# A change to a kernel

A Trainium2 kernel in Tile. Each change is traced through the code before it is run; then its result is given, and at the end why.

## The inputs

From the reference program:

~~~python
D_MODEL = 1024
BATCH = 1
SEQ = 256
DEPTH = 2
HEAD_DIM = 64
MIX_WIDTH = D_MODEL
MOBA_HEADS = 6
MLSTM_HEADS = 4
SWA_Q_HEADS = 6
SWA_KV_HEADS = 2
MOBA_WIDTH = MOBA_HEADS * HEAD_DIM
MLSTM_WIDTH = MLSTM_HEADS * HEAD_DIM
SWA_Q_WIDTH = SWA_Q_HEADS * HEAD_DIM
SWA_KV_WIDTH = SWA_KV_HEADS * HEAD_DIM
MOBA_BLOCK = 256
MOBA_TOPK = 3
MOBA_Q_CHUNK = 64
MLSTM_CHUNK = 64
CONV_WIDTH = 4
SWA_WINDOW = 128
ROPE_THETA = 10000.0
D_FF = 4 * D_MODEL
NORM_EPS = 1e-6
IN_SPLITS = (MOBA_WIDTH, MOBA_WIDTH, MOBA_WIDTH, SWA_Q_WIDTH, SWA_KV_WIDTH, SWA_KV_WIDTH, 2 * MLSTM_WIDTH, MLSTM_WIDTH, MLSTM_WIDTH, MLSTM_HEADS, MLSTM_HEADS)
IN_WIDTH = sum(IN_SPLITS)
GRID_W = 64
CTX_LEN = 256
N_Q_HEADS = 8
N_KV_HEADS = 2
GQA_GROUP = N_Q_HEADS // N_KV_HEADS
ATTN_WIDTH = N_Q_HEADS * HEAD_DIM
KV_WIDTH = N_KV_HEADS * HEAD_DIM
CONV_GROUPS = 4
CONV_WIDTH_2 = CONV_GROUPS * 64
CONV_K = 3
FOURIER_GROUPS = 4
FOURIER_GROUP_DIM = 64
N_BRANCHES = 3
D_FF_2 = 4 * D_MODEL
Q_BLOCK = 128
def setup_inputs(seed=0):
    out = dict(first_inputs(seed))
    for name, value in second_inputs(seed + 1).items():
        if name != "x":
            out[name + "_2"] = value
    return out
def setup_inputs(seed=0):
    import zlib
    import numpy as np
    out = dict(_drawn_inputs(seed))
    spreads = {}
    factors = {'conv_b': 4.109,
     'igate_b': 41.654,
     'mlstm_norm': 4.577,
     'moba_q_norm': 8.0,
     'moba_k_norm': 8.0,
     'swa_q_norm': 8.0,
     'swa_k_norm': 8.0,
     'swa_sinks': 3.645,
     'ctx_2': 8.0,
     'c_ctx_2': 3.045,
     'b_mod_2': 4.688,
     'g_norm1_2': 4.441,
     'g_norm2_2': 3.526,
     'g_q_2': 8.0,
     'g_k_2': 8.0}
    for name, (base, spread) in spreads.items():
        noise = np.random.default_rng([zlib.crc32(name.encode()), seed]).standard_normal(out[name].shape)
        drawn = base * np.exp(spread * noise) if base else spread * noise
        out[name] = __import__('jax').numpy.asarray(drawn.astype(out[name].dtype))
    for name, factor in factors.items():
        out[name] = (out[name] * factor).astype(out[name].dtype)
    return out
~~~

## The kernel

This version passes the check below. Parts that the changes do not touch are left out, as marked.

~~~python
import math
from contextlib import ExitStack
import numpy as np
import concourse.bass as bass
import concourse.tile as tile
from concourse import mybir
from concourse.masks import make_identity
F32 = mybir.dt.float32
F32R = mybir.dt.float32r
BF16 = mybir.dt.bfloat16
I32 = mybir.dt.int32
AF = mybir.ActivationFunctionType
ALU = mybir.AluOpType
AX = mybir.AxisListType
PSUM = bass.MemoryType.PSUM
P = 128
D = 1024
KC = D // P
S = 256
DEPTH = 2
# ... lines 21 to 23 left out
UNIT = 1024
# ... lines 25 to 31 left out
def _const_table():
    f = np.float32
    parts, off = [], {}
# ... lines 35 to 60 left out
    row = np.repeat((np.arange(4, dtype=f)[:, None] * inv2).astype(f), 64, axis=0)
# ... lines 62 to 87 left out
def _small_inputs(inp):
# ... lines 89 to 106 left out
    rows, roff = [], {}
# ... lines 108 to 142 left out
class Build:
# ... lines 144 to 148 left out
        self.tiny = None
        self.woff = 0
        self.HB = None
# ... lines 152 to 162 left out
    def t(self, pool, shape, tag, dt=F32, bufs=None):
        if pool is self.tiny:
            tag = self.chain + tag
        kw = {} if bufs is None else {"bufs": bufs}
        return pool.tile(shape, dt, tag=tag, name=self.nm(tag), **kw)
# ... lines 168 to 188 left out
    def row(self, name, n):
        o = self.roff[name] - self.rbase
        return self.R[:, o:o + n]
# ... lines 192 to 194 left out
    def unit(self, key, l, k0, kn, cols):
# ... lines 196 to 199 left out
        cn = len(cols)
# ... lines 201 to 205 left out
        hi = self.t(pool, [P, UNIT], "whi", F32R, bufs=b)
        lo = self.t(pool, [P, UNIT], "wlo", F32R, bufs=b)
# ... lines 208 to 211 left out
        src = self.wflat[at:at + P * n].rearrange("(p n) -> p n", p=P)
# ... lines 213 to 221 left out
    def mm3(self, out, sh, sl, mh, ml, start, stop):
        mm = self.nc.tensor.matmul
        mm(out, sh, mh, start=start, stop=False)
        mm(out, sh, ml, start=False, stop=False)
        mm(out, sl, mh, start=False, stop=stop)
    def dense_T(self, out, units, mov, first=True, last=True):
        pairs = [(h[:, k, :], lo[:, k, :]) for h, lo in units for k in range(h.shape[1])]
        assert len(pairs) == len(mov)
        for i, ((wh, wl), (mh, ml)) in enumerate(zip(pairs, mov)):
            self.mm3(out, wh, wl, mh, ml, first and i == 0, last and i == len(mov) - 1)
# ... lines 232 to 234 left out
        for i, ((wh, wl), (sh, sl)) in enumerate(zip(pairs, stat)):
            self.mm3(out, sh, sl, wh, wl, i == 0, i == len(stat) - 1)
    def units_M(self, key, l, cols, kk):
        us, k0 = [], 0
# ... lines 239 to 243 left out
    def mmt(self, cols=512):
        return self.t(self.ps_mm, [P, 512], "mm")
    def split(self, hi, lo, src):
        self.nc.scalar.activation(hi, src, AF.Copy)
        self.nc.vector.tensor_sub(lo, src, hi.bitcast(F32))
# ... lines 249 to 254 left out
    def wk(self, dt=F32):
        pool, width, bufs = self.work
        return self.t(pool, [P, width], "wk", dt, bufs=bufs)
    def sumsq(self, c, parts, st):
        nc = self.nc
        q = slice(st * S, (st + 1) * S)
        tag = "acc" if c == 0 else ("sql" if c == KC - 1 else "sq")
        sq = self.t(self.gp, [P, S], tag, bufs=1 if tag == "sq" else 2)
        nc.scalar.activation(sq, self.X[c][:, q], AF.Square)
        if tag == "sq":
            nc.gpsimd.tensor_tensor(parts[0], parts[0], sq, ALU.add)
        else:
            parts.append(sq)
    def rstd(self, parts):
        nc = self.nc
        ps = self.t(self.ps_qt, [P, 2], "qt")
        for tb in range(2):
            for i, p in enumerate(parts):
                nc.tensor.matmul(ps[:, tb:tb + 1], p[:, tb * P:(tb + 1) * P], self.ones[:, 0:1],
                                 start=i == 0, stop=i == len(parts) - 1)
        v = self.t(self.tiny, [P, 2], "nv")
        nc.vector.tensor_scalar(v, ps, 1.0 / D, EPS, ALU.mult, ALU.add)
        rc = self.t(self.gp, [P, 2], "rcol", bufs=3)
        self.rpow = nc.gpsimd.tensor_tensor(rc, v, self.mhalf[:, 0:2], ALU.pow)
        pr = self.t(self.ps_qt, [P, S], "qt")
        for tb in range(2):
            nc.tensor.transpose(pr[:, tb * P:(tb + 1) * P], rc[:, tb:tb + 1].to_broadcast([P, P]), self.cst("ident"))
        return rc, pr
    def mod_setup(self, pool):
        nc = self.nc
        self.pm = pool
# ... lines 286 to 297 left out
    def mod_step_(self, l, j):
        nc = self.nc
        w = self.t(self.pm, [P, D], "modw", bufs=2)
        nc.sync.dma_start(w, self.wmod[l, j])
        for i in range(2):
            if i == 1 and l == 1 and j >= 16:
                continue
            junk = self.t(self.pm, [P, D], "modjunk", BF16, bufs=1)
            nc.vector.scalar_tensor_tensor(junk, w, 1.0, self.crow[i], ALU.mult, ALU.mult,
                                           accum_out=self.modc[l][i][:, j:j + 1])
        if j < 47:
            return
        for i in range(2):
            n_ = 16 if (i == 1 and l == 1) else 48
            m = self.modc[l][i]
            nc.vector.tensor_tensor(m[:, :n_], m[:, :n_], self.cols(f"bm_{l}", 0, n_), ALU.add)
            g = self.modg[l][i]
# ... lines 315 to 317 left out
                nc.vector.tensor_scalar(g[:, 16:24], m[:, 16:24], 0.5, None, ALU.mult)
    def rope_tab(self, gain, l, cc, ss):
        nc = self.nc
        ta = self.t(self.ph, [P, 2, 64], f"ra_{gain}", bufs=1)
        tb = self.t(self.ph, [P, 2, 64], f"rb_{gain}", bufs=1)
        g = self.row(f"{gain}_{l}", 64)
        gs = self.row(f"{gain}_s_{l}", 64)
        for dst, tab, r in ((ta, cc, g), (tb, ss, gs)):
# ... lines 326 to 332 stand in the diff
        nc.scalar.activation(sq[:, :W], ps, AF.Square)
        s = self.t(self.tiny, [P, 16], "qs")
        nc.vector.tensor_reduce(s[:, :H], sq[:, :W].rearrange("p (h d) -> p h d", h=H), AX.X, ALU.add)
        v = self.t(self.tiny, [P, 16], "rs_v")
        nc.vector.tensor_scalar(v[:, :H], s[:, :H], 1.0 / (64 * gscale * gscale) if r2 is None else r2, EPS / (gscale * gscale), ALU.mult, ALU.add)
        y = self.rsqrt(v[:, :H], H)
        if r is not None:
            y2 = self.t(self.tiny, [P, 16], "qs")
            nc.vector.tensor_scalar(y2[:, :H], y, r, None, ALU.mult)
            y = y2[:, :H]
        qn = self.wk()
        p3 = ps.rearrange("p (h d) -> p h d", h=H)
        q3 = qn[:, :W].rearrange("p (h d) -> p h d", h=H)
# ... lines 346 to 352 stand in the diff
        nc.gpsimd.tensor_tensor(o3, q3, ta[:, tb, None, :].to_broadcast([P, H, 64]), ALU.mult)
        t2 = self.wk()
# ... lines 355 to 363 stand in the diff
            ps = self.t(self.ps_qt, [P, 2, 2, P], "qt")
            for c in range(cn):
# ... lines 366 to 398 stand in the diff
        sme = self.t(self.tiny, [P, 2], "sme")
        for tb in range(2):
            nc.scalar.activation(pp[:, tb, :], ps[:, tb, :], AF.Exp, bias=nmx[:, tb:tb + 1], accum_out=sme[:, tb:tb + 1])
        ri = self.t(self.tiny, [P, 2], "ri")
        nc.vector.reciprocal(ri, sme)
        for tb in range(2):
            nc.scalar.activation(pp[:, tb, :], pp[:, tb, :], AF.Copy, scale=ri[:, tb:tb + 1])
        pt = self.t(self.ps_tp, [P, 2, 256], "tp")
        for kb in range(2):
            for tb in range(2):
                nc.tensor.transpose(pt[:, kb, tb * P:(tb + 1) * P], pp[:, tb, kb * P:(kb + 1) * P], self.cst("ident"))
        th = self.t(self.pt, [P, 2, 256], "pth", F32R, bufs=self.TB)
        tl = self.t(self.pt, [P, 2, 256], "ptl", F32R, bufs=self.TB)
        self.split(th, tl, pt)
        self.pv([v[j][:, vb + kb, :] for kb in range(2)], th, tl, j, yhi, ylo)
    def pv(self, v, th, tl, j, yhi, ylo):
        nc = self.nc
        py = self.t(self.ps_py, [P, 512], "py")[:, 0:S]
# ... lines 417 to 420 left out
        rows = slice(64 * j, 64 * j + 64)
        other = slice(64 - 64 * j, 128 - 64 * j)
        t = self.t(self.gp, [P, S], "nt", bufs=2)[rows, :]
        nc.scalar.activation(t, py[other, :], AF.Copy)
        nc.vector.tensor_tensor(t, py[rows, :], t, ALU.add)
        self.split(yhi[rows, :], ylo[rows, :], t)
    def attnA(self, q, Z, v, vc, j, yhi, ylo, mask, sink=None, pool=None):
        nc = self.nc
        blk = (slice(0, P), slice(P, 3 * P))
        ps = self.t(self.ps_sc, [P, 512], "sc")
# ... lines 431 to 435 left out
        for tb in range(2):
# ... lines 437 to 441 left out
        sme = self.t(self.tiny, [P, 2], "sme")
        for tb in range(2):
            nc.scalar.activation(pp[:, blk[tb]], pp[:, blk[tb]], AF.Exp, bias=nmx[:, tb:tb + 1], accum_out=sme[:, tb:tb + 1])
        if sink is not None:
            es = self.t(self.tiny, [P, 2], "es")
            nc.scalar.activation(es, nmx, AF.Exp, bias=sink)
            nc.vector.tensor_tensor(sme, sme, es, ALU.add)
        ri = self.t(self.tiny, [P, 2], "ri")
        nc.vector.reciprocal(ri, sme)
        for tb in range(2):
            nc.vector.tensor_scalar(pp[:, blk[tb]], pp[:, blk[tb]], ri[:, tb:tb + 1], None, ALU.mult)
        yield
        pt = self.t(self.ps_tp, [P, 512], "tp")
        for i in range(3):
            nc.tensor.transpose(pt[:, i * P:(i + 1) * P], pp[:, i * P:(i + 1) * P], self.cst("ident"))
        th = self.t(self.pt, [P, 384], "pth", bufs=self.TB)
        nc.scalar.activation(th, pt[:, 0:384], AF.Copy)
        yield
        py = self.t(pool or self.ps_py, [P, 512], "qt" if pool else "py")
        nc.tensor.matmul(py[:, 0:S], v[:, 0, vc:vc + P], th[:, 0:S], start=True, stop=False)
# ... lines 462 to 468 stand in the diff
        tl = self.t(self.pt, [P, 4, 256], "ptl", F32R, bufs=self.TB)
# ... lines 470 to 476 stand in the diff
            sme = self.t(self.tiny, [P, 2], "sme")
            nc.scalar.activation(pp, ps, AF.Exp, bias=nmx[:, 0:1], accum_out=sme[:, 0:1])
            ri = self.t(self.tiny, [P, 2], "ri")
            nc.vector.reciprocal(ri[:, 0:1], sme[:, 0:1])
            nc.scalar.activation(pp, pp, AF.Copy, scale=ri[:, 0:1])
            pt = self.t(self.ps_tp, [P, 4, P], "tp")
            for kb in range(4):
                nc.tensor.transpose(pt[:, kb, :], pp[:, kb * P:(kb + 1) * P], self.cst("ident"))
            self.split(th[:, :, ts_], tl[:, :, ts_], pt)
        self.pv([v[j][:, kb, :] for kb in range(4)], th, tl, j, yhi, ylo)
    def U(self):
        return (self.t(self.up, [P, 512], "uhi", F32R, bufs=8), self.t(self.up, [P, 512], "ulo", F32R, bufs=8))
    def Uc(self, n):
        us = [self.U() for _ in range(8 * n // 512)]
        per = 512 // n
        return [tuple(a[:, (c % per) * n:(c % per + 1) * n] for a in us[c // per]) for c in range(8)]
    def prepA(self, c, gname, l, acc):
        nc = self.nc
        self.sumsq(c, acc, 0)
        return self.splitA(c, gname, l)
    def splitA(self, c, gname, l):
        nc = self.nc
        hi = self.t(self.ph, [P, S], "hhi", F32R, bufs=8)
        lo = self.t(self.ph, [P, S], "hlo", F32R, bufs=8)
        g = self.col(f"{gname}_{l}", c)
# ... lines 502 to 504 left out
    def layerA(self, l, H, acc):
        nc = self.nc
        ident = self.cst("ident")
        stat = [[(h[:, tb * P:(tb + 1) * P], lo[:, tb * P:(tb + 1) * P]) for h, lo in H] for tb in range(2)]
        Y = [self.U() for _ in range(4)]
        ych = [(Y[c // 2][0][:, (c % 2) * S:(c % 2 + 1) * S], Y[c // 2][1][:, (c % 2) * S:(c % 2 + 1) * S]) for c in range(8)]
        def tokmajor(cols, kk):
            us = self.units_M("w_in", l, cols, kk)
# ... lines 513 to 518 left out
        def queries(cols, gain):
            nch = len(cols) // P
            qr = []
            for tb, ps in enumerate(tokmajor(cols, 2)):
                qr.append(self.qk_norm_rope(ps[:, :len(cols)], 2 * nch, tb, tabs[gain], r2q[:, tb:tb + 1], rc[:, tb:tb + 1], gscale=0.125))
            qt = [self.t(self.up, [P, 512], "ulo", bufs=8) for _ in range(2)]
            for c0 in range(0, nch, 2):
                cn = min(2, nch - c0)
# ... lines 527 to 538 left out
        def new_Z():
            z = self.t(self.up, [P, 512], "uhi", bufs=8)
            Z = [z[:, j * S:(j + 1) * S] for j in range(2)]
            nc.gpsimd.memset(Z[0][64:128, :], 0.0)
            nc.gpsimd.memset(Z[1][0:64, :], 0.0)
            return Z
        with self.tc.tile_pool(name=f"att{l}", bufs=1, reuse_waits="tile") as self.pt:
# ... lines 546 to 559 left out
            rc, pr = self.rstd(acc)
            rrow = self.t(self.ph, [P, S], "rrow", bufs=1)
            nc.scalar.activation(rrow, pr, AF.Copy)
            r2 = self.t(self.ph, [P, 2], "r2", bufs=2)
# ... lines 564 to 566 left out
            for i in range(4):
                ps = pq[i] if i < 2 else xqk(i)
                xp = self.t(self.pt, [P, S + 3], "xp", bufs=2)
# ... lines 570 to 579 left out
                else:
                    for j in range(2):
                        rows = slice(64 * j, 64 * j + 64)
# ... lines 583 to 638 left out
            with self.tc.issue_after(self.rpow.ins):
                tabs = {g: self.rope_tab(g, l, "cc", "ss") for g in ("moba_q_norm", "moba_k_norm", "swa_q_norm", "swa_k_norm")}
# ... lines 641 to 643 left out
            kr = []
# ... lines 645 to 678 left out
            for tb in range(2):
# ... lines 680 to 690 left out
                sq = self.s1()
# ... lines 692 to 699 left out
            for c in range(2):
# ... lines 701 to 704 left out
                yh, yl = ych[c]
# ... lines 706 to 712 left out
            kr = []
# ... lines 714 to 738 left out
            for c in range(3):
                for j in range(2):
                    hp = 2 * c + j
                    heads.append(self.attnA(qTs[c], Zs[j], sv, 0, j, *ych[5 + c], self.cst("mask_w"), sink[:, hp:hp + 1], self.ps_qt if j else None))
# ... lines 743 to 750 left out
        acc = []
        H = []
        for d in range(KC):
            if d < 6:
                po = pacc[d // 2][:, (d % 2) * S:(d % 2 + 1) * S]
            else:
                u = self.unit(wkey, l, 0, 8, np.arange(d * P, (d + 1) * P))
                po = self.mmt()[:, :S]
                self.dense_T(po, [u], ych)
            nc.vector.tensor_tensor(self.X[d][:, :S], self.X[d][:, :S], po, ALU.add)
            H.append(self.prepA(d, "ln2", l, acc))
        rc, pr = self.rstd(acc)
        rsq = self.t(self.ph, [P, S], "rsq", bufs=1)
        nc.scalar.activation(rsq, pr, AF.Square)
        self.mark(f"A{l}.mlp")
# ... lines 766 to 771 stand in the diff
            self.work = (pm, 512, 6)
            jobs = [(0, j) for j in range(24 * l, 24 * l + 24)]
            for g in range(2):
                us = []
                for f in range(16):
                    u = self.unit("w_up", l, 0, 8, np.arange((g * 16 + f) * P, (g * 16 + f + 1) * P))
                    if f % 2 == 0:
                        ps = self.mmt()
                        U = self.U()
                    self.dense_T(ps[:, (f % 2) * S:(f % 2 + 1) * S], [u], H)
                    if f % 2 == 1:
                        self.relu2(U, ps)
                        for q in range(2):
                            us.append((U[0][:, q * S:(q + 1) * S], U[1][:, q * S:(q + 1) * S]))
                        if f == 3 and g == 0:
                            with self.tc.issue_after(self.anchor.ins):
# ... lines 788 to 793 stand in the diff
                    self.dense_T(ps[:, :S], w, us)
                    tmp = self.wk()
                    nc.vector.tensor_tensor(tmp[:, :S], ps[:, :S], rsq, ALU.mult)
                    self.anchor = nc.vector.tensor_tensor(self.X[d][:, :S], self.X[d][:, :S], tmp[:, :S], ALU.add)
                    if g == 1:
                        if l + 1 < DEPTH:
# ... lines 800 to 845 stand in the diff
        self.load_rows(l, "b", "c")
        streams = [0] if last else [0, 1]
# ... lines 848 to 854 stand in the diff
        tk = self.rope_tab("g_k_2", l, "cc2", "ss2")
        if last:
            self.PB, self.TB = 3, 2
        Y = self.Uc(N)
# ... lines 859 to 876 stand in the diff
            def queries(us, tbs):
# ... lines 878 to 887 stand in the diff
                for i in range(2):
                    def proj(off):
                        u = self.unit("w_in_2", l, 0, 8, np.arange(off + i * P, off + (i + 1) * P))
                        ps = self.mmt()
                        self.dense_T(ps[:, :N], [u], Hn)
                        return ps
                    ps = proj(B_C)
                    c = self.wk()
                    nc.scalar.activation(c[:, :N], ps[:, :N], AF.Copy)
                    ps = proj(B_X)
                    up = self.t(self.pt, [P, 2, S + 2], "upad", bufs=1)
# ... lines 899 to 902 left out
                    y = self.wk()
# ... lines 904 to 908 left out
                    self.split(Y[i][0][:, :N], Y[i][1][:, :N], y[:, :N])
            def fourier():
                self.mark(f"B{l}.four")
                dft = self.cst("dft").rearrange("p (b n) -> p b n", b=2)
                for s in streams:
                    for c in range(2):
# ... lines 915 to 917 left out
                        ab = self.wk()
                        nc.scalar.activation(ab, ps, AF.Copy)
# ... lines 920 to 922 left out
                        q = slice(s * S, (s + 1) * S)
                        self.split(Y[2 + c][0][:, q], Y[2 + c][1][:, q], p2[:, :S])
            kv_cols, f_cols, q_cols = np.arange(B_K, B_K + 256), np.arange(B_F, B_F + 256), _head_cols(B_Q, GQA_PERM)
            U_ = lambda cols, kk: self.units_M("w_in_2", l, cols, kk)
            if last:
                q = queries(U_(q_cols, 2), [0, 1])
                four(U_(f_cols, 4), [0, 1])
                u = U_(kv_cols, 4)
                kv(u, [0, 1])
                kv(u, [2, 3])
                conv()
# ... lines 934 to 940 stand in the diff
                    kv(u1, t)
                    four(u2, t)
                u = U_(q_cols, 2)
                for st, t in ((1, [2, 3]), (0, [0, 1])):
                    self.chain = "p"
                    q = queries(u, t)
# ... lines 947 to 953 stand in the diff
            macc = [self.t(self.pt, [P, N], f"macc{d}", bufs=1) for d in range(KC)]
            def gate(b, d):
                u = self.unit("w_in_2", l, 0, 8, np.arange(B_G + b * D + d * P, B_G + b * D + (d + 1) * P))
                ps = self.mmt()
                self.dense_T(ps[:, :N], [u], Hn)
                t = self.wk()
                nc.scalar.activation(t[:, :N], ps[:, :N], AF.Tanh, scale=0.5)
                return t
            def branch(b, t, w, d, y, dst):
                ps = self.mmt()
                self.dense_T(ps[:, :N], [(w[0][:, :, d * P:(d + 1) * P], w[1][:, :, d * P:(d + 1) * P])], y)
                nc.vector.scalar_tensor_tensor(dst, t[:, :N], 1.0, ps[:, :N], ALU.add, ALU.mult)
            for b, key in ((0, "w_conv_out_2"), (1, "w_four_out_2")):
                ys = [(Y[2 * b + c][0][:, :N], Y[2 * b + c][1][:, :N]) for c in range(2)]
                for d in range(KC):
# ... lines 969 to 973 left out
                    else:
                        tmp = self.wk()
# ... lines 976 to 978 left out
            ya = [(Y[4 + c][0][:, :N], Y[4 + c][1][:, :N]) for c in range(4)]
            for d in range(KC):
                if d % 2 == 0:
                    w = self.unit(("w_attn_out_2", arow), l, 0, 4, np.arange(d * P, (d + 2) * P))
                t = gate(2, d)
                tmp = self.wk()
                branch(2, t, w, d % 2, ya, tmp[:, :N])
                nc.gpsimd.tensor_tensor(macc[d], macc[d], tmp[:, :N], ALU.add)
            ms = self.Uc(N)
            for d in range(KC):
# ... lines 989 to 1005 stand in the diff
        per = 512 // N
        jobs = [] if last else [(1, j) for j in range(48)]
        pm = ExitStack()
        if jobs:
            mod_pool = pm.enter_context(self.tc.tile_pool(name="modB", bufs=1, reuse_waits="tile"))
        def mod():
            if jobs and g:
                self.mod_step(*jobs.pop(0))
        for g in range(ng):
            if g == 1 and jobs:
                with self.tc.issue_after(self.anchor.ins):
                    self.mod_setup(mod_pool)
            us = []
            f = 0
            while f < nf:
                head = 3 if g == 0 and f == 0 and not last else per
                uu = [self.unit("w_ff1_2", l, 0, 8, np.arange((g * nf + f + i) * P, (g * nf + f + i + 1) * P)) for i in range(head)]
                if head == 3:
                    pp = [self.mmt() for _ in range(3)]
                    for st in streams:
                        q = slice(st * S, (st + 1) * S)
                        for i in range(3):
                            self.dense_T(pp[i][:, q], [uu[i]], [(h[:, q], lo[:, q]) for h, lo in H])
                    for i in range(3):
# ... lines 1030 to 1035 stand in the diff
                    for i in range(per):
                        q = slice(i * N, (i + 1) * N)
                        self.dense_T(ps[:, q], [uu[i]], Hn)
                        us.append((U[0][:, q], U[1][:, q]))
                    self.relu2(U, ps)
# ... lines 1041 to 1052 stand in the diff
                    for st in ss:
                        q = slice(st * S, (st + 1) * S)
                        self.anchor = nc.vector.scalar_tensor_tensor(self.X[d][:, q], ps[:, q], self.modc[l][st][:, 40 + d:41 + d], self.X[d][:, q], ALU.mult, ALU.add)
                        if g == ng - 1:
                            if last:
# ... lines 1058 to 1067 stand in the diff
        for tb in tbs:
            ps = self.mmt()
# ... lines 1070 to 1084 stand in the diff
            self.gp = ctx.enter_context(tc.tile_pool(name="gp", bufs=1))
            self.tiny = ctx.enter_context(tc.tile_pool(name="tiny", bufs=3))
            self.up = ctx.enter_context(tc.tile_pool(name="up", bufs=8))
            self.ps_mm = ctx.enter_context(tc.tile_pool(name="ps_mm", bufs=3, space=PSUM))
            self.ps_sc = ctx.enter_context(tc.tile_pool(name="ps_sc", bufs=2, space=PSUM))
            self.ps_tp = ctx.enter_context(tc.tile_pool(name="ps_tp", bufs=1, space=PSUM))
            self.ps_py = ctx.enter_context(tc.tile_pool(name="ps_py", bufs=1, space=PSUM))
            self.ps_qt = ctx.enter_context(tc.tile_pool(name="ps_qt", bufs=1, space=PSUM))
            self.X = [self.t(self.gp, [P, 512], f"X{c}") for c in range(KC)]
            self.C = self.t(self.gp, [P, self.cols_d.shape[1]], "C")
            self.ident = self.t(self.gp, [P, P], "ident")
            make_identity(nc, self.ident)
            self.ones = self.t(self.gp, [P, 1], "ones")
            self.modc = [[self.t(self.gp, [P, 48], f"modc{l}{i}") for i in range(2)] for l in range(DEPTH)]
            self.modg = [[self.t(self.gp, [P, 24], f"modg{l}{i}") for i in range(2)] for l in range(DEPTH)]
            nc.vector.memset(self.ones, 1.0)
            self.mhalf = self.t(self.gp, [P, 16], "mhalf")
            nc.vector.memset(self.mhalf, -0.5)
            self.WR, self.WB = 3, 4
            self.wp = ctx.enter_context(tc.tile_pool(name="wp", bufs=1))
            for c in range(KC):
                nc.sync.dma_start(self.X[c][:, :S], self.xT[c])
# ... lines 1107 to 1111 left out
            with tc.tile_pool(name="phA", bufs=1, reuse_waits="tile") as self.ph:
# ... lines 1113 to 1115 left out
                acc = []
                H = []
                for c in range(KC):
                    H.append(self.splitA(c, "ln1", 0))
                    x, sq = self.X[c][:, :S], self.X[c][:, S:]
                    if c % 2 == 0:
                        nc.scalar.activation(sq, x, AF.Square)
                        acc.append(sq)
                    else:
                        nc.gpsimd.tensor_tensor(sq, x, x, ALU.mult)
                        nc.vector.tensor_tensor(acc[-1], acc[-1], sq, ALU.add)
                        if c % 4 == 3:
                            last = acc.pop()
                            nc.vector.tensor_tensor(acc[-1], acc[-1], last, ALU.add)
                for l in range(DEPTH):
                    H, acc = self.layerA(l, H, acc)
            with tc.tile_pool(name="phB", bufs=1, reuse_waits="tile") as self.ph:
                self.work = (self.ph, 512, 4)
# ... lines 1134 to 1140 stand in the diff
    flat = np.empty((_W_TOTAL,), np.float32)
    for off, key, l, k0, kn, cols in plan:
        perm = None
        if isinstance(key, tuple):
            key, perm = key
        w = inp[key][l]
        w = w[k0 * P:(k0 + kn) * P] if perm is None else w[perm[k0 * P:(k0 + kn) * P]]
        w = w[:, cols[0]:cols[-1] + 1] if len(cols) == cols[-1] - cols[0] + 1 and np.all(np.diff(cols) == 1) else w[:, cols]
        cn = len(cols)
        flat[off:off + P * kn * cn].reshape(P, kn, cn)[:] = w.reshape(kn, P, cn).transpose(1, 0, 2)
    return flat
def build(inp):
# ... lines 1153 to 1155 left out
    cols, coff, rows, roff = _small_inputs(inp)
    arr = {
        "in_x": np.ascontiguousarray(inp["x"][0].T).reshape(KC, P, S),
        "in_ctx": np.ascontiguousarray(inp["ctx_2"][0].T).reshape(KC, P, S),
        "in_wmod": np.ascontiguousarray(inp["w_mod_2"].transpose(0, 2, 1)).reshape(DEPTH, 48, P, D),
        "in_cvec": np.stack([inp["c_2"][0], inp["c_ctx_2"]]),
        "in_cols": cols, "in_rows": rows, "in_consts": consts,
    }
    ap = {k: nc.dram_tensor(k, v.shape, F32, kind="ExternalInput").ap() for k, v in arr.items()}
    wflat = nc.dram_tensor("in_w", (_W_TOTAL,), F32, kind="ExternalInput").ap()
# ... lines 1166 to 1180 left out
~~~

## The check

Each version is built for the chip and then run in the instruction-level simulator with its race detector on. The run must end, and the outputs must be finite and agree with the reference within bounds. A version can fail by a data race, a semaphore race, a deadlock, NaN or inf, wrong values, a read of memory that it has not written, or a refusal by the build. The simulator fills memory that was never written with NaN and refuses most reads of bytes that still belong to an earlier tile. Tile gives a tile its slot at its first write; tiles of one tag take their slots in the order in which the code first writes them, while other ready work may be reordered; a deadlock over slots is found when the kernel is built. The race detector takes semaphore waits and drains, with what follows from them, as order. Queue order serves between TensorE's matmuls and transposes, except in the row-tile case below; on another engine it does not order a compute instruction's write after an earlier compute instruction's read, whatever the distance. It also counts as data races, when nothing orders them, two engines on one PSUM bank and 32-partition quadrant, reads included; two matmuls from different row tiles of one tiling mode into one bank and quadrant; and two Pool instructions in which different Q7 cores both read or both write the same 16 partitions, the cores being counted from each operand's start partition. A wait on an engine's compute instruction covers its earlier compute instructions. Most reads of SBUF or PSUM bytes last written under another tensor's name are refused, padding included.

## Change 1, to the kernel above

~~~diff
--- before.py
+++ after.py
@@ -326,7 +326,7 @@
             src = self.cst(tab).rearrange("p (b d) -> p b d", b=2)
             nc.gpsimd.tensor_tensor(dst, src, r[:, None, :].to_broadcast([P, 2, 64]), ALU.mult)
         return ta, tb
-    def qk_norm_rope(self, ps, H, tb, tabs, r2=None, r=None, gain=None, gscale=1.0):
+    def qk_norm_rope(self, ps, H, tb, tabs, r2=None, r=None, gain=None, gscale=1.0, twice=False):
         nc = self.nc
         W = H * 64
         sq = self.wk()
@@ -346,7 +346,13 @@
         nc.vector.tensor_tensor(q3, p3, y[:, :, None].to_broadcast([P, H, 64]), ALU.mult)
         t1 = self.wk()
         o3 = t1[:, :W].rearrange("p (h d) -> p h d", h=H)
+        if twice:
+            out = self.wk()
+            o4 = out[:, :2 * W].rearrange("p (h r d) -> p h r d", h=H, r=2)
         if tabs is None:
+            if twice:
+                nc.vector.tensor_tensor(o4, q3[:, :, None, :].to_broadcast([P, H, 2, 64]), gain[:, None, None, :].to_broadcast([P, H, 2, 64]), ALU.mult)
+                return out
             nc.vector.tensor_tensor(o3, q3, gain[:, None, :].to_broadcast([P, H, 64]), ALU.mult)
             return t1
         ta, tbb = tabs
@@ -355,9 +361,12 @@
         t3 = t2[:, :W].rearrange("p (h d) -> p h d", h=H)
         nc.gpsimd.tensor_tensor(t3[:, :, 0:32], q3[:, :, 32:64], tbb[:, tb, None, 0:32].to_broadcast([P, H, 32]), ALU.mult)
         nc.gpsimd.tensor_tensor(t3[:, :, 32:64], q3[:, :, 0:32], tbb[:, tb, None, 32:64].to_broadcast([P, H, 32]), ALU.mult)
+        if twice:
+            nc.vector.tensor_tensor(o4, o3[:, :, None, :].to_broadcast([P, H, 2, 64]), t3[:, :, None, :].to_broadcast([P, H, 2, 64]), ALU.add)
+            return out
         nc.vector.tensor_tensor(t1[:, :W], t1[:, :W], t2[:, :W], ALU.add)
         return t1
-    def q_to_T(self, qr, NCH, hi, lo):
+    def q_to_T(self, qr, NCH, Q):
         nc = self.nc
         for c0 in range(0, NCH, 2):
             cn = min(2, NCH - c0)
@@ -366,33 +375,19 @@
                 for tb in range(2):
                     nc.tensor.transpose(ps[:, c, tb, :], qr[tb][:, (c0 + c) * P:(c0 + c + 1) * P], self.cst("ident"))
             src = ps[:, 0:cn].rearrange("p c b t -> p c (b t)")
-            self.split(hi[:, c0:c0 + cn, :], lo[:, c0:c0 + cn, :], src)
-    def k_to_Z(self, ps, Z, c0, n):
-        for j in range(2):
-            rows = slice(64 * j, 64 * j + 64)
-            zh, zl = Z[j]
-            self.split(zh[rows, c0:c0 + n], zl[rows, c0:c0 + n], ps[rows, :n])
-    def new_Z(self, n, tag=None):
-        Z = []
-        u = None if tag else self.U()
-        for j in range(2):
-            if tag:
-                zh = self.t(self.pt, [P, n], f"{tag}h{j}", F32R, bufs=1)
-                zl = self.t(self.pt, [P, n], f"{tag}l{j}", F32R, bufs=1)
-            else:
-                zh, zl = u[0][:, j * n:(j + 1) * n], u[1][:, j * n:(j + 1) * n]
-            rows = slice(64 - 64 * j, 128 - 64 * j)
-            self.nc.gpsimd.memset(zh[rows, :].bitcast(F32), 0.0)
-            self.nc.gpsimd.memset(zl[rows, :].bitcast(F32), 0.0)
-            Z.append((zh, zl))
-        return Z
-    def attn256(self, qhi, qlo, Zj, zc, v, vb, j, yhi, ylo):
+            for j in range(2):
+                rows, other = slice(64 * j, 64 * j + 64), slice(64 - 64 * j, 128 - 64 * j)
+                hi = Q[j][rows, c0:c0 + cn, :]
+                nc.scalar.activation(hi, src[rows], AF.Copy)
+                nc.vector.tensor_sub(Q[j][other, c0:c0 + cn, :], src[rows], hi.bitcast(F32))
+    def attn256(self, q, Zj, zc, v, vb, j, yhi, ylo):
         nc = self.nc
         zh, zl = Zj
         ps = self.t(self.ps_sc, [P, 2, 256], "sc")
         for tb in range(2):
             ts_ = slice(tb * P, (tb + 1) * P)
-            self.mm3(ps[:, tb, :], qhi[:, ts_], qlo[:, ts_], zh[:, zc:zc + 256], zl[:, zc:zc + 256], True, True)
+            nc.tensor.matmul(ps[:, tb, :], q[:, ts_], zh[:, zc:zc + 256], start=True, stop=False)
+            nc.tensor.matmul(ps[:, tb, :], q[:, ts_], zl[:, zc:zc + 256], start=False, stop=True)
         nmx = self.t(self.tiny, [P, 2], "nmx")
         pp = self.t(self.pt, [P, 2, 256], "pp", bufs=self.PB)
         nc.vector.tensor_reduce(nmx, ps, AX.X, ALU.max, negate=True)
@@ -462,7 +457,7 @@
         nc.tensor.matmul(py[:, P:S], v[:, 1, vc:vc + P], th[:, S:S + P], start=False, stop=True)
         rows = slice(64 * j, 64 * j + 64)
         self.split(yhi[rows, :], ylo[rows, :], py[rows, 0:S])
-    def attn512(self, qhi, qlo, Zj, v, j, yhi, ylo):
+    def attn512(self, q, Zj, v, j, yhi, ylo):
         nc = self.nc
         zh, zl = Zj
         th = self.t(self.pt, [P, 4, 256], "pth", F32R, bufs=self.TB)
@@ -470,7 +465,8 @@
         for tb in range(2):
             ts_ = slice(tb * P, (tb + 1) * P)
             ps = self.t(self.ps_sc, [P, 512], "sc")
-            self.mm3(ps, qhi[:, ts_], qlo[:, ts_], zh, zl, True, True)
+            nc.tensor.matmul(ps, q[:, ts_], zh, start=True, stop=False)
+            nc.tensor.matmul(ps, q[:, ts_], zl, start=False, stop=True)
             nmx = self.t(self.tiny, [P, 2], "nmx")
             nc.vector.tensor_reduce(nmx[:, 0:1], ps, AX.X, ALU.max, negate=True)
             pp = self.t(self.pt, [P, 512], "pp", bufs=self.PB)
@@ -766,6 +762,8 @@
         if l == DEPTH - 1:
             self.hctx = ExitStack()
             self.hp = self.hctx.enter_context(self.tc.tile_pool(name="hB", bufs=1, side="right", reuse_waits="tile"))
+            self.xctx = ExitStack()
+            self.xp = self.xctx.enter_context(self.tc.tile_pool(name="xgB", bufs=1, side="right", reuse_waits="tile"))
         acc = []
         Hn = []
         with self.tc.tile_pool(name=f"modA{l}", bufs=1, reuse_waits="tile") as pm:
@@ -788,6 +786,15 @@
                                 self.mod_setup(pm)
                         if jobs and (g or f > 3):
                             self.mod_step(*jobs.pop(0))
+                if g == 1:
+                    assert not jobs
+                    if l == DEPTH - 1:
+                        ctx_parts = []
+                        for c in range(KC):
+                            self.sumsq(c, ctx_parts, 1)
+                        self.HB = self.new_H()
+                        xg = [self.norm_pre(0, 0, 1, c, self.xp) for c in range(KC)]
+                        self.norm_mod(0, 0, 1, ctx_parts, xg, self.HB)
                 for d in range(KC):
                     w = [self.unit("w_down", l, g * 16 + 8 * q, 8, np.arange(d * P, (d + 1) * P)) for q in range(2)]
                     ps = self.mmt()
@@ -800,46 +807,46 @@
                             Hn.append(self.prepA(d, "ln1", l + 1, acc))
                         else:
                             self.sumsq(d, acc, 0)
-                    for _ in range(2 if len(jobs) > 16 else 1):
+                            Hn.append(self.norm_pre(0, 0, 0, d, self.xp))
+                    for _ in range(2 if len(jobs) > 14 else 1):
                         if jobs:
                             self.mod_step(*jobs.pop(0))
-                    if not jobs and l == DEPTH - 1 and not self.HB:
-                        ctx_parts = []
-                        for c in range(KC):
-                            self.sumsq(c, ctx_parts, 1)
-                        self.HB = self.new_H()
-                        self.norm_mod(0, 0, 1, ctx_parts, self.HB)
             assert not jobs
         return Hn, acc
     def split_scaled(self, hi, lo, src, r):
         self.nc.scalar.activation(hi, src, AF.Copy, scale=r)
         self.nc.vector.scalar_tensor_tensor(lo, src, r, hi.bitcast(F32), ALU.mult, ALU.subtract)
-    def relu2(self, U, ps, n=512):
-        nc = self.nc
+    def relu2(self, U, ps):
         rl = self.wk()
-        nc.scalar.activation(rl[:, :n], ps[:, :n], AF.Relu)
-        nc.scalar.activation(U[0][:, :n], rl[:, :n], AF.Square)
+        self.nc.scalar.activation(rl, ps, AF.Relu)
+        self.square(U, rl)
+    def square(self, U, rl):
+        nc = self.nc
+        nc.scalar.activation(U[0], rl, AF.Square)
         sq = self.wk()
-        nc.gpsimd.tensor_tensor(sq[:, :n], rl[:, :n], rl[:, :n], ALU.mult)
-        self.anchor = nc.vector.tensor_sub(U[1][:, :n], sq[:, :n], U[0][:, :n].bitcast(F32))
+        nc.gpsimd.tensor_tensor(sq, rl, rl, ALU.mult)
+        self.anchor = nc.vector.tensor_sub(U[1], sq, U[0].bitcast(F32))
     def new_H(self):
         return [(self.t(self.hp, [P, 512], "hhi", F32R, bufs=8), self.t(self.hp, [P, 512], "hlo", F32R, bufs=8))
                 for _ in range(KC)]
-    def norm_mod(self, l, which, st, parts, H):
+    def norm_pre(self, l, which, st, c, pool):
+        q = slice(st * S, (st + 1) * S)
+        xg = self.t(pool, [P, S], "xg", bufs=8)
+        g = self.modg[l][st][:, 8 * which + c:8 * which + c + 1]
+        self.nc.scalar.activation(xg, self.X[c][:, q], AF.Copy, scale=g)
+        return xg
+    def norm_mod(self, l, which, st, parts, xg, H):
         nc = self.nc
         _, pr = self.rstd(parts)
         q = slice(st * S, (st + 1) * S)
         for c in range(KC):
             t = self.t(self.gp, [P, S], "nt", bufs=2)
-            nc.vector.tensor_tensor(t, self.X[c][:, q], pr, ALU.mult)
-            g = self.modg[l][st][:, 8 * which + c:8 * which + c + 1]
+            hi, lo = H[c][0][:, q], H[c][1][:, q]
             sh = self.modc[l][st][:, 24 * which + c:24 * which + c + 1]
-            nc.vector.tensor_scalar(t, t, g, sh, ALU.mult, ALU.add)
-            hi, lo = H[c][0][:, q], H[c][1][:, q]
-            nc.scalar.activation(hi, t, AF.Copy)
-            eng = nc.gpsimd if c % 2 else nc.vector
-            eng.tensor_tensor(lo, t, hi.bitcast(F32), ALU.subtract)
-    def layerB(self, l, acc):
+            nc.vector.tensor_tensor(t, xg[c], pr, ALU.mult)
+            nc.scalar.activation(hi, t, AF.Identity, bias=sh)
+            nc.vector.scalar_tensor_tensor(lo, t, sh, hi.bitcast(F32), ALU.add, ALU.subtract)
+    def layerB(self, l, acc, xg):
         nc = self.nc
         ident = self.cst("ident")
         last = l == DEPTH - 1
@@ -848,7 +855,8 @@
         N = S * len(streams)
         H = self.HB
         if l == 0:
-            self.norm_mod(0, 0, 0, acc, H)
+            self.norm_mod(0, 0, 0, acc, xg, H)
+            self.xctx.close()
         Hn = [(h[:, :N], lo[:, :N]) for h, lo in H]
         stat = [[(h[:, tb * P:(tb + 1) * P], lo[:, tb * P:(tb + 1) * P]) for h, lo in H] for tb in range(4)]
         tq = self.rope_tab("g_q_2", l, "cc2", "ss2")
@@ -859,18 +867,21 @@
         with self.tc.tile_pool(name=f"attB{l}", bufs=1, reuse_waits="tile") as self.pt:
             self.mark(f"B{l}.kv")
             self.chain = "p"
-            Z = self.new_Z(2 * S, "zb")
+            Z = [[self.t(self.pt, [P, 2 * S], f"z{p}{j}", F32R, bufs=1) for p in "hl"] for j in range(2)]
             v = [self.t(self.pt, [P, 4, P], f"v{j}", F32R, bufs=1) for j in range(2)]
             Fs = [self.t(self.pt, [P, 2, S], "Fs", bufs=len(streams)) for _ in streams]
             tbs = [0, 1] if last else [2, 3, 0, 1]
             def kv(us, tbs):
-                pk = self.t(self.ps_qt, [P, 2, P], "qt")
+                pk = self.t(self.ps_qt, [P, 2, 2, P], "qt")
                 for tb, ps in self.tokmajor2(us, stat, tbs):
                     for j in range(2):
                         self.split(v[j][:, tb, 64 * j:64 * j + 64], v[j][:, tb, 64 - 64 * j:128 - 64 * j], ps[:, P + 64 * j:P + 64 * j + 64])
-                    kr = self.qk_norm_rope(ps[:, :P], 2, tb, tk if tb < 2 else None, gain=self.row(f"g_k_2_{l}", 64))
-                    nc.tensor.transpose(pk[:, tb % 2, :], kr[:, :P], ident)
-                self.k_to_Z(pk.rearrange("p b t -> p (b t)"), Z, tbs[0] * P, S)
+                    kr = self.qk_norm_rope(ps[:, :P], 2, tb, tk if tb < 2 else None, gain=self.row(f"g_k_2_{l}", 64), twice=True)
+                    for j in range(2):
+                        nc.tensor.transpose(pk[:, j, tb % 2, :], kr[:, j * P:(j + 1) * P], ident)
+                ks = slice(tbs[0] * P, tbs[0] * P + S)
+                for j in range(2):
+                    self.split(Z[j][0][:, ks], Z[j][1][:, ks], pk[:, j].rearrange("p b t -> p (b t)"))
             def four(us, tbs):
                 for tb, ps in self.tokmajor2(us, stat, tbs):
                     nc.scalar.activation(Fs[tb // 2][:, tb % 2, :], ps[:, :S], AF.Copy)
@@ -878,10 +889,9 @@
                 qr = []
                 for tb, ps in self.tokmajor2(us, stat, tbs):
                     qr.append(self.qk_norm_rope(ps, 8, tb, tq if tb < 2 else None, gain=self.row(f"g_q_2_{l}", 64), gscale=0.125))
-                hi = self.t(self.pt, [P, 4, S], "qhi", F32R, bufs=1)
-                lo = self.t(self.pt, [P, 4, S], "qlo", F32R, bufs=1)
-                self.q_to_T(qr, 4, hi, lo)
-                return hi, lo
+                Q = [self.t(self.pt, [P, 4, S], f"q{j}", F32R, bufs=1) for j in range(2)]
+                self.q_to_T(qr, 4, Q)
+                return Q
             def conv():
                 self.chain = ""
                 self.mark(f"B{l}.conv")
@@ -934,7 +944,7 @@
                 fourier()
                 self.chain = "h"
                 self.mark(f"B{l}.heads")
-                self.attnB(0, *q, Z, v, Y)
+                self.attnB(0, q, Z, v, Y)
             else:
                 u1, u2 = U_(kv_cols, 4), U_(f_cols, 4)
                 for t in ([2, 3], [0, 1]):
@@ -947,7 +957,7 @@
                     if st == 1:
                         fourier()
                     self.chain = "h"
-                    self.attnB(st, *q, Z, v, Y)
+                    self.attnB(st, q, Z, v, Y)
                 conv()
             self.chain = ""
             self.mark(f"B{l}.gate")
@@ -989,17 +999,37 @@
                 self.split(*ms[d], macc[d])
         self.mark(f"B{l}.wo")
         H = self.new_H()
+        pool = ExitStack()
+        px = pool.enter_context(self.tc.tile_pool(name=f"xg{l}", bufs=1, reuse_waits="tile"))
+        if last:
+            for d in range(KC):
+                sh = self.modc[l][0][:, 24 + d:25 + d]
+                self.split(H[d][0][:, S:S + 2], H[d][1][:, S:S + 2], sh.to_broadcast([P, 2]))
         for st in streams:
             q = slice(st * S, (st + 1) * S)
-            parts = []
+            parts, xg = [], []
             for d in range(KC):
                 u = self.unit("w_o_2", l, 0, 8, np.arange(d * P, (d + 1) * P))
                 ps = self.mmt()
                 self.dense_T(ps[:, :S], [u], [(h[:, q], lo[:, q]) for h, lo in ms])
                 nc.vector.scalar_tensor_tensor(self.X[d][:, q], ps[:, :S], self.modg[l][st][:, 16 + d:17 + d], self.X[d][:, q], ALU.mult, ALU.add)
                 self.sumsq(d, parts, st)
-            self.norm_mod(l, 1, st, parts, H)
+                if not last:
+                    xg.append(self.norm_pre(l, 1, st, d, px))
+                else:
+                    g = self.modg[l][0][:, 8 + d:9 + d]
+                    nc.scalar.activation(H[d][0][:, :S], self.X[d][:, :S], AF.Copy, scale=g)
+                    nc.vector.scalar_tensor_tensor(H[d][1][:, :S], self.X[d][:, :S], g, H[d][0][:, :S].bitcast(F32), ALU.mult, ALU.subtract)
+            if last:
+                _, pr = self.rstd(parts)
+                rrow = self.t(self.gp, [P, S], "nt", bufs=2)
+                nc.scalar.activation(rrow, pr, AF.Copy)
+            else:
+                self.norm_mod(l, 1, st, parts, xg, H)
+        pool.close()
         Hn = [(h[:, :N], lo[:, :N]) for h, lo in H]
+        if last:
+            Hn = [(h[:, :S + 2], lo[:, :S + 2]) for h, lo in H]
         self.mark(f"B{l}.mlp")
         ng = 2 * len(streams)
         nf = 32 // ng
@@ -1030,6 +1060,20 @@
                         U = self.U()
                         us.append(U)
                         self.relu2(U, pp[i])
+                elif last:
+                    U = self.U()
+                    rl = self.wk()
+                    for i in range(2):
+                        q = slice(i * S, (i + 1) * S)
+                        ps = self.mmt()
+                        self.dense_T(ps[:, :S + 2], [uu[i]], Hn)
+                        t = self.wk()
+                        nc.vector.tensor_tensor(t[:, :S], ps[:, :S], rrow, ALU.mult)
+                        b = self.t(self.tiny, [P, 1], "sh")
+                        nc.vector.tensor_copy(b, ps[:, S:S + 1])
+                        nc.scalar.activation(rl[:, q], t[:, :S], AF.Relu, bias=b)
+                        us.append((U[0][:, q], U[1][:, q]))
+                    self.square(U, rl)
                 else:
                     ps = self.mmt()
                     U = self.U()
@@ -1041,12 +1085,17 @@
                 f += head
                 mod()
             passes = [[st] for st in streams] if g == ng - 1 else [streams]
-            acc = [[], []]
+            acc, xgs = [[], []], [[], []]
+            if g == ng - 1 and not last:
+                assert not jobs
+                self.HB = self.new_H()
             for ss in passes:
                 a, b = ss[0] * S, (ss[-1] + 1) * S
                 mov = [(h[:, a:b], lo[:, a:b]) for h, lo in us]
                 for d in range(KC):
                     mod()
+                    if g == 1:
+                        mod()
                     w = [self.unit("w_ff2_2", l, g * nf + 8 * q, 8, np.arange(d * P, (d + 1) * P)) for q in range(nf // 8)]
                     ps = self.mmt()
                     self.dense_T(ps[:, a:b], w, mov)
@@ -1058,10 +1107,9 @@
                                 nc.sync.dma_start(self.out[d], self.X[d][:, :S])
                             else:
                                 self.sumsq(d, acc[st], st)
+                                xgs[st].append(self.norm_pre(l + 1, 0, st, d, mod_pool))
                 if g == ng - 1 and not last:
-                    if ss[0] == 0:
-                        self.HB = self.new_H()
-                    self.norm_mod(l + 1, 0, ss[0], acc[ss[0]], self.HB)
+                    self.norm_mod(l + 1, 0, ss[0], acc[ss[0]], xgs[ss[0]], self.HB)
         assert not jobs
         pm.close()
     def tokmajor2(self, us, stat, tbs):
@@ -1070,15 +1118,15 @@
             n = us[0][0].shape[2]
             self.dense_M(ps[:, :n], us, stat[tb])
             yield tb, ps[:, :n]
-    def attnB(self, s, hi, lo, Z, v, Y):
+    def attnB(self, s, Q, Z, v, Y):
         for c in range(4):
             for j in range(2):
                 yh, yl = Y[4 + c]
                 q = slice(s * S, (s + 1) * S)
                 if s == 0:
-                    self.attn512(hi[:, c, :], lo[:, c, :], Z[j], v, j, yh[:, q], yl[:, q])
+                    self.attn512(Q[j][:, c, :], Z[j], v, j, yh[:, q], yl[:, q])
                 else:
-                    self.attn256(hi[:, c, :], lo[:, c, :], Z[j], S, v, 2, j, yh[:, q], yl[:, q])
+                    self.attn256(Q[j][:, c, :], Z[j], S, v, 2, j, yh[:, q], yl[:, q])
     def run(self):
         tc, nc = self.tc, self.nc
         with ExitStack() as ctx:
@@ -1134,7 +1182,7 @@
                 self.PB, self.TB = 2, 1
                 self.load_consts(self.na, self.consts_d.shape[1])
                 for l in range(DEPTH):
-                    self.layerB(l, acc)
+                    self.layerB(l, acc, H)
             self.hctx.close()
         assert self.woff == _W_TOTAL, (self.woff, _W_TOTAL)
 def _pack(plan, inp):
~~~

### Trace

1. Hunks in the diff's order.
- `qk_norm_rope`: `twice`, a further "wk" tile `out`, and 4-dim views.
- `q_to_T`: writes two tiles `Q[j]`, with the residual placed on the opposite 64 partitions. `k_to_Z` and `new_Z` go, with their Pool memsets.
- `attn256`, `attn512`: two matmuls replace three.
- `layerA`: pool "xgB" on the right side, the context norm moved ahead of the `d` loop, the job threshold changed from 16 to 14.
- `relu2` is divided into `relu2` and `square`; `norm_pre` is new and `norm_mod` is rewritten.
- `layerB`: `xg` argument, `xctx.close()`, `Z` tiles, `pk` of [P,2,2,P], tags "q0"/"q1", pool `xg{l}`, the last layer's norm folded into ff1, doubled `mod()` at g=1, `HB` made earlier, `xgs`.
- `attnB` and the `layerB` call follow the new signatures.

2. Does `twice` fit the slots of "wk"? In layer B `self.work = (self.ph, 512, 4)`. With rope the first writes are sq, qn, t1, t2, out. The fifth takes sq's slot, and sq's last reader is the `tensor_reduce` near the top. No cycle arises. With `tabs is None`, t1 is never written, so it takes no slot, and only `out` is returned. Width 2W = 256 is below 512.

3. Are the 4-dim operands legal? `o4` is [P,2,2,64], so there are three free dims beside the partition. The Trainium skill's page on DVE scalar operands gives tensor_tensor three 3-D patterns, and its SBUF page keeps partitions out of the step pairs. Three free dims fit. All operands start at partition 0.

4. What does the doubled key contain? For h=0, `out` columns 0..63 and 64..127 both hold head 0; columns 128..255 hold head 1 twice. `kr[:, j * P:(j + 1) * P]` transposed gives head j on rows 0..63 and again on 64..127. `pk` is 2*2*128*4 = 2048 bytes, one bank. Each (j, tb%2) block is written before `split(Z[j][0][:, ks], ...)`. With tbs [2,3], ks is 256..511; with [0,1], 0..255. `attn256` takes zc = S = 256, which is the [2,3] part. All 128 rows of Z are written, so the missing memsets leave no hole.

5. Is `Q[j]` complete, and does the product match? For j=0: rows 0..63 get hi by ScalarE, and `Q[j][other, ...]`, rows 64..127, get `src[rows] - hi`. For j=1 the halves swap. For NCH=4, c0 = 0 and 2 with cn=2 cover all four chunks. Then q·zh + q·zl = hi·zh + lo·zh + hi·zl + lo·zl, the old sum plus a tiny term. The DVE inputs are one from PSUM and one from SBUF, both starting at 64j; only the output starts elsewhere. The VectorE page's hang condition needs two SBUF tensor inputs in different quadrants, and here there is one. The output's shifted start only makes the instruction held.

6. Do two engines meet on one bank there? ScalarE and VectorE both read `src`. The second needs hi from the first, which orders a pair. The next j's ScalarE read against this j's VectorE read is same-bank within one tensor, which Tile serializes.

7. Do the jobs of layer A reach zero at `assert not jobs`? 24 jobs. At g=0, f=5,7,...,15 pops 6, leaving 18. In the d loop: d=0 has 18>14, leaving 16; d=1 has 16>14, leaving 14; d=2..7 pop one each, leaving 8. At g=1, f=1,3,...,15 pops 8, leaving 0. The assert holds for both layers, and at l=1 job (0,47) has completed modc[0] and modg[0] in program order before `norm_pre(0, 0, 1, ...)`.

8. Is the context in `X[c][:, 256:]` by then? The loading lines are left out. The earlier version popped its last job at g=1, d=0 and read the same columns there. Only one d trip lies between, and its printed lines write `[:, :S]` alone.

9. Can "xg" deadlock in xgB? Eight context tiles fill eight slots; `norm_mod(0, 0, 1, ...)` reads them all before `norm_pre(0, 0, 0, d, self.xp)` writes again. Those eight live until `layerB` l=0, after phA closes, which is harmless since the pool is on the right. `xctx` closes before `hctx`, so the stack order holds. "acc" and "sql" have two slots each; ctx_parts are released by `rstd` and the main ones take the others.

10. Does `norm_mod` keep its value? Old: x*r*g + sh. New: xg = x*g, t = xg*r, hi = t + sh, lo = (t + sh) - hi. Each `t` is one of two "nt" slots, released after lo. Equal up to rounding.

11. Jobs of layer B, l=0: ng=4, nf=8, per=1. g=0 pops none. g=1: 8 in the while loop, then 16 in d, giving 24. g=2: 8+8, giving 40. g=3: 8 in the while loop, giving 48. `assert not jobs` before the passes holds, so modg[1] is final before `norm_pre(l + 1, ...)`. With empty jobs the later `mod()` calls do nothing. xgs for stream 0 are read by norm_mod before stream 1 writes the eight slots.

12. Is `HB` made too early? `new_H` only names tiles; slots come at the first write, in `norm_mod` after pass 0. By then every ff1 matmul that reads the old H has been written in the code.

13. The folded norm of the last layer. H columns 0..255 hold x*g split, 256..257 hold sh split. `Hn` is `[:, :S + 2]`, so 258 columns, all written. ff1 gives W·(xg) and W·sh; `t = ps*rrow`, then `Relu(t + b)` with b = ps column 256. That is W·(xg*r + sh), the old argument. `pr` holds r per token on every row, and `rrow` copies it. `sh` uses column 24+d, g uses 8+d, as which=1 asks.

14. Does `rrow` survive? It holds one of two "nt" slots to the end. After it, no printed line in the last layer asks for "nt": `norm_mod` is under `not last`. No starvation.

15. The `elif last` loop: per=2, two units, U halves 0..255 and 256..511. "wk" first writes: t0, rl, t1, sq, four slots at most. `us` gets views before `square` writes them, but the matmuls reading them come after the while loop. At the first trip f=0 and the last f=14, eight U per g meet bufs=8 as before. `b` in tiny is written by VectorE before ScalarE uses it; the later `a, b =` rebinds the name harmlessly, and `g` is rebound by the for loop.

16. Other callers: `relu2(U, ps)` always has 512 written columns: two 256 halves in layer A, N=512 at l=0. `unit` calls keep their number and order, so the `_W_TOTAL` assert is untouched.

17. Space: xgB adds 8 KiB beside modA and phA; modB also gains 8 KiB. The total cannot be formed from the printed lines. In the last layer pool `xg1` opens with no tile; the Trainium skill does not say how that is treated.

18. Weighing: no ordering, counting or numeric fault was found. The riskiest new access is the cross-half residual write into `Q[j][other]`, closed by the two `j` trips covering both halves and by hi being read only after ScalarE writes it. Remaining doubt is the unformed space sum and the empty pool. The forecast is that the version should pass.

Verdict before the run: it passes the check (chance of passing: 86 in 100).

### Result

The version passed the check.

## Why change 1 passed

A near version read memory that it had not written, or went out of bounds:

~~~text
RuntimeError: Attempt to read data for sbuf tensor modg10_18_100 (id: 23) accessed memory that's uninitialized
~~~

From that version to this one (the hunks that bear on the fault; 6 others are left out):

~~~diff
--- before.py
+++ after.py
@@ -1083,4 +1088,5 @@
             acc, xgs = [[], []], [[], []]
             if g == ng - 1 and not last:
+                assert not jobs
                 self.HB = self.new_H()
             for ss in passes:
@@ -1089,4 +1095,6 @@
                 for d in range(KC):
                     mod()
+                    if g == 1:
+                        mod()
                     w = [self.unit("w_ff2_2", l, g * nf + 8 * q, 8, np.arange(d * P, (d + 1) * P)) for q in range(nf // 8)]
                     ps = self.mmt()
~~~

The easiest place to break is the read of the gain table in the last group of layer B at `l == 0`. `norm_pre(l + 1, 0, st, d, mod_pool)` reads `self.modg[1][0]` inside the `d` loop, and `mod_step_` goes past `if j < 47: return` to the modg lines only at its last job.

With `if g == 1: mod()` the 48 jobs run out in time. Group 0 pops none, group 1 pops 8 + 16 = 24, group 2 pops 16 (40), and the while loop of group 3 pops 8 (48). `assert not jobs` then holds before the first pass.

The near version lacks that second `mod()` and the assert. Its counts are 16, 32, then 40 after the while loop of group 3. At pass 0, `d` = 0, one more pop makes 41, and `norm_pre` reads `modg10`, which nothing has written. The message names that tensor as uninitialized, so the evidence pins the cause. The rule comes from the code's job count and the message.

The kernel before the change also popped singly. It was protected because `norm_mod` read `modg` only after all eight `d` of pass 0, at 40 + 8 = 48.

On a chip. No chip run of this version is shown, and a pass in the simulator leaves that open.

The trace in hindsight. The forecast was right. Step 11 decided it: its counts 24, 40 and 48 recount correctly, and it ties the assert to `modg[1]` being final before `norm_pre`. Step 7's counts for layer A (18, 16, 14, 8, 0) also hold. Step 18 named the write into `Q[j][other]` as riskiest, where the near run shows the gain table was the exposed read. Step 8 rested partly on left-out lines that load the context. The doubts of step 17, the unformed space sum and the empty pool `xg1`, are settled for the build and simulator by the pass.

To carry over. When a read of a table moves earlier into a loop that also runs the jobs filling it, count the jobs popped before the first such read, and check that the one job which writes the table is among them.
